# A change to a kernel

A Trainium2 kernel in Tile. Each change is traced through the code before it is run; then its result is given, and at the end why.

## The inputs

From the reference program:

~~~python
D_MODEL = 1024
BATCH = 1
SEQ = 2048
DEPTH = 1
D_MIX = 2 * D_MODEL
D_ATT = D_MIX // 2
ATT_HEAD_DIM = 64
ATT_HEADS = D_ATT // ATT_HEAD_DIM
ATT_STEPS = 128
DILATIONS = (1, 4, 16)
D_SSM = D_MIX - D_ATT
SSM_HEAD_DIM = 64
SSM_HEADS = D_SSM // SSM_HEAD_DIM
SSM_GROUPS = 2
SSM_STATE = 128
CONV_WIDTH = 4
CHUNK = 128
D_CONV = D_SSM + 2 * SSM_GROUPS * SSM_STATE
D_IN_PROJ = 4 * D_ATT + D_SSM + D_CONV + SSM_HEADS
SPLITS = (D_ATT, 2 * D_ATT, 3 * D_ATT, 4 * D_ATT, 4 * D_ATT + D_SSM, 4 * D_ATT + D_SSM + D_CONV)
NORM_EPS = 1e-5
kernel_name = 'hybrid_dilated_attn_ssd_block'
_drawn_inputs = setup_inputs
def setup_inputs(seed: int = 0) -> dict:
    key = jax.random.key(seed)
    ks = jax.random.split(key, 14)
    beta = (8.0 * DEPTH) ** -0.25
    f32 = jnp.float32
    x = jax.random.normal(ks[0], (BATCH, SEQ, D_MODEL), f32)
    col_scale = np.ones((D_IN_PROJ,), np.float32)
    col_scale[2 * D_ATT:3 * D_ATT] = beta
    col_scale[4 * D_ATT + D_SSM:4 * D_ATT + 2 * D_SSM] = beta
    w_in = jax.random.normal(ks[1], (DEPTH, D_MODEL, D_IN_PROJ), f32) * (D_MODEL ** -0.5) * jnp.asarray(col_scale)
    conv_w = jax.random.normal(ks[2], (DEPTH, CONV_WIDTH, D_CONV), f32) * (CONV_WIDTH ** -0.5)
    conv_b = 0.02 * jax.random.normal(ks[3], (DEPTH, D_CONV), f32)
    dt0 = jnp.exp(jax.random.uniform(ks[4], (DEPTH, SSM_HEADS), f32, math.log(1e-3), math.log(1e-1)))
    dt_bias = dt0 + jnp.log(-jnp.expm1(-dt0))
    a_log = jnp.log(jax.random.uniform(ks[5], (DEPTH, SSM_HEADS), f32, 1.0, 16.0))
    d_skip = 1.0 + 0.1 * jax.random.normal(ks[6], (DEPTH, SSM_HEADS), f32)
    att_norm_g = 1.0 + 0.1 * jax.random.normal(ks[7], (DEPTH, D_ATT), f32)
    ssm_norm_g = 1.0 + 0.1 * jax.random.normal(ks[8], (DEPTH, D_SSM), f32)
    w_out = jax.random.normal(ks[9], (DEPTH, D_MIX, D_MODEL), f32) * (D_MIX ** -0.5) * beta
    ln_g = 1.0 + 0.1 * jax.random.normal(ks[10], (DEPTH, D_MODEL), f32)
    ln_b = 0.02 * jax.random.normal(ks[11], (DEPTH, D_MODEL), f32)
    return {'x': x, 'w_in': w_in, 'conv_w': conv_w, 'conv_b': conv_b, 'dt_bias': dt_bias,
            'a_log': a_log, 'd_skip': d_skip, 'att_norm_g': att_norm_g, 'ssm_norm_g': ssm_norm_g,
            'w_out': w_out, 'ln_g': ln_g, 'ln_b': ln_b}
def setup_inputs(seed=0):
    import zlib
    import numpy as np
    out = dict(_drawn_inputs(seed))
    spreads = {}
    factors = {'conv_b': 3.806, 'ln_b': 2.849, 'd_skip': 2.683}
    for name, (base, spread) in spreads.items():
        noise = np.random.default_rng([zlib.crc32(name.encode()), seed]).standard_normal(out[name].shape)
        drawn = base * np.exp(spread * noise) if base else spread * noise
        out[name] = __import__('jax').numpy.asarray(drawn.astype(out[name].dtype))
    for name, factor in factors.items():
        out[name] = (out[name] * factor).astype(out[name].dtype)
    return out
~~~

## The kernel

This version passes the check below. Parts that the changes do not touch are left out, as marked.

~~~python
from contextlib import ExitStack
import numpy as np
import concourse.bass as bass
import concourse.tile as tile
from concourse import mybir
from concourse._compat import with_exitstack
F32 = mybir.dt.float32
F32R = mybir.dt.float32r
AF = mybir.ActivationFunctionType
OP = mybir.AluOpType
PSUM = bass.MemoryType.PSUM
DRAM = bass.MemoryType.DRAM
S = 2048
D = 1024
NR = 16
NJ = 128
# ... lines 17 to 22 left out
def hybrid_layer(ctx, tc, xT, xc, w52, wv, convw, convb, dtb, alog, dskp, gcol, wout,
# ... lines 24 to 28 left out
    consts = ctx.enter_context(tc.tile_pool(name="consts", bufs=1))
    dram = ctx.enter_context(tc.tile_pool(name="scr", bufs=1, space=DRAM))
    def dtile(name, shape):
        return dram.tile(shape, F32, name=name, tag=name)
# ... lines 33 to 50 left out
    ident = consts.tile([128, 128], F32, name="ident")
    one = consts.tile([128, 1], F32, name="one")
# ... lines 53 to 56 left out
    def evac(i, o, a):
        if i % 2:
            nc.vector.tensor_copy(o, a)
        else:
            nc.scalar.copy(o, a)
    LEFT = ("B11", "T1", "B21", "T2", "B22", "T4", "T3")
    with ExitStack() as c1:
        pp = c1.enter_context(tc.tile_pool(name="pp", bufs=5, space=PSUM))
        ss = c1.enter_context(tc.tile_pool(name="ss", bufs=3, space=PSUM))
        tp = c1.enter_context(tc.tile_pool(name="tp", bufs=1, reuse_waits="tile"))
        def operand(nm):
            return [tp.tile([128, 4, 512], F32R, name=f"T{nm}{x}") for x in "hl"]
# ... lines 69 to 72 left out
        ts = early.enter_context(tc.tile_pool(name="ts", bufs=1, reuse_waits="tile"))
        vp = vstage.enter_context(tc.tile_pool(name="vp", bufs=1, side="right", reuse_waits="tile"))
# ... lines 75 to 83 left out
        vw, vr, rows = {}, {}, {}
        def ask_v(pc, k, queue=nc.gpsimd):
# ... lines 86 to 93 left out
        def ask_rows(key, src, cuts=1):
            rows[key] = st = ts.tile([128, 1024], F32, name="st", bufs=5)
# ... lines 96 to 109 left out
        def v_mm(ps, pc, i, r, k, which=(0, 1, 2)):
# ... lines 111 to 133 left out
        def sums_first(k, c):
# ... lines 135 to 139 left out
            nm, o, a, b = (("T1", b11, b12, b11), ("T3", b12, b22, b12), ("T2", b22, b22, b11),
# ... lines 141 to 151 left out
        def sums_part(pool, p, k, r, c):
            b11, b12, b21, b22 = r[0][:, 0:512], r[0][:, 512:1024], r[1][:, 0:512], r[1][:, 512:1024]
            nm, o, a, b = (("T1", b11, b12, b11), ("T3", b12, b22, b12), ("T2", b22, b22, b11),
# ... lines 155 to 176 left out
        for n, (i, pc, k) in enumerate(order):
# ... lines 178 to 205 left out
        def token_side(p):
            T = []
            def step(nm):
                def f():
                    T.append([tp.tile([128, 4, 512], F32R, name=f"T{nm}{x}") for x in "hl"])
# ... lines 211 to 215 left out
        def column_load(ct0, ct1, queue=nc.gpsimd, part=False):
            q = {}
            def load(nm, ct, h):
                q[nm] = wr.tile([128, 4, 128], F32, name="wr")
                queue.dma_start(q[nm], w52[ct][:, 4 * h:4 * h + 4, :])
            def first():
                q["S1"] = wr.tile([128, 4, 128], F32, name="wr")
                load("A11", ct0, 0)
# ... lines 224 to 227 left out
        def column_side(q, save=None):
            W = []
            tt = lambda o, a, b, op=OP.subtract: nc.vector.tensor_tensor(q[o], q[a], q[b], op=op)
            def slot():
                W.append(wp.tile([128, 2, 4, 128], F32R, name="w"))
# ... lines 233 to 246 left out
        def column_reload(u, q):
            W = []
            def step(i):
# ... lines 250 to 252 left out
                else:
                    nm = {0: "A11", 2: "A12", 5: "A22"}[i]
# ... lines 255 to 265 left out
        def products(W, T, fin, to=None):
            def mm(ps, i, start=True):
                w, (th, tl) = W[i], T[i]
                for k in range(4):
                    nc.tensor.matmul(ps, w[:, 0, k], th[:, k], start=start and k == 0, stop=False,
                                     skip_group_check=not start)
                    nc.tensor.matmul(ps, w[:, 0, k], tl[:, k], start=False, stop=False,
                                     skip_group_check=not start)
                    nc.tensor.matmul(ps, w[:, 1, k], th[:, k], start=False, stop=(k == 3),
                                     skip_group_check=not start)
# ... lines 276 to 286 left out
            pa, pd, pc, pb = [pp.tile([128, 512], F32, name="pp") for _ in range(4)]
# ... lines 288 to 348 left out
        def conv_steps(U, i):
            acc, out = {}, []
            def first(c):
                acc[c] = ss.tile([128, 512], F32, name="ss")
                nc.scalar.activation(acc[c], U[:, 4 * c:4 * c + 4, :].rearrange("p s j -> p (s j)"), AF.Copy,
                                     scale=cw[:, i, 0:1])
# ... lines 355 to 357 left out
            def last(c):
                if c == 0:
                    out.append(cp.tile([128, 16, NR, 8], F32, name="co", bufs=1))
# ... lines 361 to 381 left out
        def decays(dp):
# ... lines 383 to 421 left out
            pc = ss.tile([128, 512], F32, name="ss")
            a2 = adt.rearrange("p n h -> p (n h)")
            nc.tensor.matmul(pc[:, 0:256], tri, a2, start=True, stop=True)
            nc.tensor.matmul(pc[:, 256:512], ones, a2, start=True, stop=True)
            nc.vector.tensor_copy(cs, v3(pc[:, 0:256]))
            nc.vector.tensor_tensor(een, v3(pc[:, 256:496]), cs[:, 0:15], op=OP.subtract)
            nc.scalar.activation(een, een, AF.Exp)
            nc.scalar.activation(dec, v3(pc[:, 256:496]), AF.Exp)
            yield
            pt2 = ss.tile([128, 512], F32, name="ss")
            for i in range(2):
                nc.tensor.transpose(pt2[:, i * 128:(i + 1) * 128],
                                    cs.rearrange("p n h -> p (n h)")[:, i * 128:(i + 1) * 128], ident)
# ... lines 435 to 437 left out
        def copy_v(b):
            nc.gpsimd.dma_start(d_v[1][b], dap(d_v[0], (b % 4 * 512 + b // 4 * 16) * D, [[64 * D, 8], [1, 16 * D]]))
# ... lines 440 to 453 left out
        def ssd1(A):
            n, g, xs, bc, csb = [A[k] for k in ("n", "g", "xs", "bc", "csb")]
            px = ss.tile([128, 512], F32, name="ss")
            for c in range(4):
                nc.tensor.transpose(px[:, c * 128:(c + 1) * 128], xs[:, c, :], ident)
# ... lines 459 to 461 left out
            nc.tensor.transpose(pb[:, 0:128], bc[:, 0, :], ident)
            nc.tensor.matmul(pb[:, 128:256], bc[:, 0, :], bc[:, 1, :], start=True, stop=True)
            if n < 15:
                A["bs"] = bs = [sd.tile([128, 128], F32R, name=f"bs{p}", bufs=b) for p, b in (("h", 2), ("l", 1))]
                nc.scalar.copy(bs[0], pb[:, 0:128])
# ... lines 467 to 469 left out
            for h in range(8):
                nc.scalar.activation(mt[:, h, :], csb[:, h, :], AF.Relu, scale=-1.0,
                                     bias=cs[:, n, 8 * g + h:8 * g + h + 1])
        def ssd2(A):
            n, g, csb, mt, pb = [A[k] for k in ("n", "g", "csb", "mt", "pb")]
            nc.scalar.activation(mt, mt, AF.Exp, scale=-1.0)
# ... lines 476 to 479 left out
            if n < 15:
                A["xds"] = xds = [sd.tile([128, 512], F32R, name=f"xde{p}") for p in "hl"]
                nc.scalar.copy(xds[0], A["xde"])
                nc.gpsimd.tensor_tensor(xds[1], A["xde"], xds[0].bitcast(F32), op=OP.subtract)
            if n:
                A["e2"] = e2 = sd.tile([128, 4, 128], F32, name="e2")
                ce = csb.rearrange("p (q a) l -> p q a l", a=2)
                for a in range(2):
                    nc.scalar.activation(e2[64 * a:64 * a + 64], ce[64 * a:64 * a + 64, :, a, :], AF.Exp)
# ... lines 489 to 493 left out
        def ssd4(A):
# ... lines 495 to 509 left out
            for c in range(4):
                nc.vector.scalar_tensor_tensor(xd[:, c], A["xs"][:, c], dsk[:, 4 * g + c:4 * g + c + 1],
                                               pd[:, 128 * c:128 * c + 128], op0=OP.mult, op1=OP.add)
            if n:
                nc.gpsimd.tensor_tensor(xd, xd, y, op=OP.add)
        def ssd5(A):
            n, g, xd, zt = [A[k] for k in ("n", "g", "xd", "zt")]
            if n < 15:
# ... lines 518 to 521 left out
                if n:
                    nc.vector.tensor_tensor(H[g], H[g], pst, op=OP.add)
# ... lines 524 to 540 left out
        with tc.manual_schedule(engines=QUEUES):
# ... lines 542 to 549 left out
            for n, (i, pc, k) in enumerate(order):
# ... lines 551 to 553 left out
                for f in plan.pop(n, ()):
                    f()
                if n == 42:
                    early.close()
                    wp = c1.enter_context(tc.tile_pool(name="wp", bufs=7, reuse_waits="tile"))
                    wr = c1.enter_context(tc.tile_pool(name="wr", bufs=7, reuse_waits="tile"))
# ... lines 560 to 567 left out
                if n < 7:
                    for j in range(3):
                        for r in range(8):
                            v_mm(pst[r], pc, i, r, k, (j,))
                    continue
                for r in range(8):
                    v_mm(pst[r], pc, i, r, k)
                if k == 7:
                    for r in range(8):
                        v_out(pst[r], pc, 8 * i + r)
        vstage.close()
        ev = c1.enter_context(tc.tile_pool(name="ev", bufs=6, reuse_waits="tile"))
        late = c1.enter_context(tc.tile_pool(name="late", bufs=1))
# ... lines 581 to 589 left out
        cs = late.tile([128, 16, 16], F32, name="cs")
        een = late.tile([128, 15, 16], F32, name="een")
        dec = late.tile([128, 15, 16], F32, name="dec")
        T = [T0[nm] for nm in LEFT]
# ... lines 594 to 599 left out
        def ssd_plan():
            nonlocal sd, H
            cps.close()
            sd = c1.enter_context(tc.tile_pool(name="sd", bufs=1, side="right", reuse_waits="tile"))
# ... lines 604 to 606 left out
            for i, at in enumerate(spots):
                n0 = at - count[0]
# ... lines 609 to 613 left out
        cp = cps.enter_context(tc.tile_pool(name="cpa", bufs=1, side="right", reuse_waits="tile"))
        E = mybir.EngineType
        with tc.manual_schedule(engines={E.PE, E.DVE, E.Activation, E.Pool}):
            sub = ExitStack()
            dps = decays(sub.enter_context(tc.tile_pool(name="dtp", bufs=1, side="right", reuse_waits="tile")))
# ... lines 619 to 623 left out
            for j in range(16):
                later.setdefault(35 + 4 * j // 3, []).append(lambda j=j: wout_load(16 + j))
            for j in (12, 13, 14, 19, 20, 21, 27, 33):
                later.setdefault(j, []).append(lambda: next(dps, None))
            for j in range(16):
                later.setdefault(86 + 4 * j, []).append(lambda j=j: copy_v(j))
            for j in range(8):
                later.setdefault(3 + 4 * j, []).append(lambda j=j: keep_T(f"T{j // 2 + 1}", j % 2))
            sums = sub.enter_context(tc.tile_pool(name="sums", bufs=1, side="right", reuse_waits="tile"))
            raws = {0: sums_load(sums, 1, 0)}
            for m, (ph, (kind, i)) in enumerate(jobs):
                p = ph % 2
                nT = T
# ... lines 637 to 659 left out
                elif kind == "c":
# ... lines 661 to 666 left out
                elif kind == "s":
                    fin = fin_zs(p, i)
                elif kind == "z":
# ... lines 670 to 680 left out
                products(W, T, fin, to)
                W, T, q = nW, nT, q2
                if m == 4:
                    sub.close()
                    sums = sub.enter_context(tc.tile_pool(name="wo", bufs=1, side="right", reuse_waits="tile"))
                if m == 9:
                    sub.close()
                    cps.close()
                    cp = cps.enter_context(tc.tile_pool(name="cpb", bufs=1, side="right", reuse_waits="tile"))
            while any(later.values()):
                flush()
    with ExitStack() as c2:
        qk = [c2.enter_context(tc.tile_pool(name=f"qk{i}", bufs=1, side="right", reuse_waits="tile")) for i in range(2)]
        stp = c2.enter_context(tc.tile_pool(name="stp", bufs=2, side="right", reuse_waits="tile"))
        cm_ = c2.enter_context(tc.tile_pool(name="cm", bufs=1, side="right", reuse_waits="tile"))
        psN = c2.enter_context(tc.tile_pool(name="psN", bufs=1, space=PSUM, reuse_waits="tile"))
        io = c2.enter_context(tc.tile_pool(name="io", bufs=1, reuse_waits="tile"))
        psS = c2.enter_context(tc.tile_pool(name="psS", bufs=4, space=PSUM, reuse_waits="tile"))
        psT = c2.enter_context(tc.tile_pool(name="psT", bufs=2, space=PSUM, reuse_waits="tile"))
        f2 = lambda a: a.rearrange("p r j -> p (r j)")
        f4 = lambda a: a.rearrange("p a b j -> p (a b j)")
        def load_pair(pr):
            A = {"pr": pr, "num": [], "tab": {}, "v": {}, "vs": {}}
            A["st"] = stp.tile([128, 192], F32, name="st")
            return A
        def load_x(A, x):
            t = qk[A["pr"] % 2].tile([128, NR, NJ], F32, name=x)
            nc.gpsimd.dma_start(f2(t), (d_q if x == "q" else d_k)[A["pr"]])
            A[x] = {0: t} if x == "q" else t
        def load_tab(A, d, queue=nc.sync):
            pr = A["pr"]
            tb = A["tab"][d] = io.tile([128, 2, (128, 320, 320)[d]], F32, name=f"tb{d}", bufs=1)
            c0 = (0, 128, 448)[d]
            queue.dma_start(tb, tabs[2 * pr:2 * pr + 2, :, c0:c0 + tb.shape[2]].rearrange("h p c -> p h c"))
        def load_v(A, x, d):
            o, t, c0 = int(x == "vs"), io.tile([128, 16, 128], F32, name=x, bufs=3), A["pr"] * 128
            A[x][d] = t
            if d == 0:
                for j in range(4):
                    nc.gpsimd.dma_start(t[j:128:4], dap(d_v[0], j * D + c0, [[64 * D, 32], [4 * D, 16], [1, 128]]))
            else:
                nc.gpsimd.dma_start(t[:, 0:16 - o], dap(d_v[d % 2], 64 * o * D + c0,
                                                        [[D, 128], [128 * D, 16 - o], [1, 128]]))
        def stat(A, k, d, h, blk):
            kh = 2 * k + h
            if d == 0:
                c = kh * 16 + blk
            elif d == 1:
                c = 64 + blk // 4 * 16 + kh * 4 + blk % 4
            else:
                c = 128 + kh * 16 + blk
            return A["st"][:, c:c + 1]
        def first(d, qd, b):
            return d == 0 or qd == 0 and (d == 1 or b == 0)
        def permute(A, d):
            src, t = A["q"][0], io.tile([128, 16, 128], F32, name="ex", bufs=3)
# ... lines 737 to 743 left out
                else:
                    nc.gpsimd.tensor_copy(
                        t.rearrange("p n (a r j) -> p n a r j", a=2, j=4)[:, 4 * i:4 * i + 4],
                        src.rearrange("p r (n a j) -> p n a r j", a=2, j=4)[:, 4 * i:4 * i + 4])
        def cols(d, qd, half, i):
            w = 128 if first(d, qd, 2 * i + half) else 192
            return slice(384 - w, 384) if i else slice(0, w)
        def keys(A, d, qd, bq, h, a):
            k, f = A["k"][64 * h:64 * h + 64], first(d, qd, bq)
            if d == 0:
                return k[:, 4 * qd + bq, :]
            w = 16 if d == 1 else 4
            j = 2 * w * (qd if d == 1 else 4 * qd + bq)
# ... lines 757 to 852 stand in the diff
            ps = psT.tile([128, 512], F32, name="T")
            nc.tensor.transpose(ps[0:w, 0:128], st[:, 128 * part:128 * part + w], ident)
            t = cm_.tile([128, 128], F32, name="sT", bufs=1)
            rows, j = ((slice(64, 128), 16), (slice(0, 64), 4))[part]
            if part == 0:
                nc.scalar.copy(t[0:64], ps[0:64, 0:128])
            nc.scalar.copy(t[rows].rearrange("p (r a j) -> p a r j", a=2, j=j),
                           ps[rows, 0:128].rearrange("p (a r j) -> p a r j", a=2, j=j))
            if part == 0:
                nc.sync.dma_start(dap(dst, 0, [[128, 64], [1, 128]]), t[0:64])
                for n in range(4):
                    nc.sync.dma_start(dap(dst, 4 * S + 32 * n, [[512, 16], [128, 4], [1, 32]]),
                                      t[64 + 16 * n:80 + 16 * n].rearrange("b (s j) -> b s j", j=32))
            else:
                for kh in range(4):
                    nc.sync.dma_start(dap(dst, (8 + kh) * S, [[8, 16], [128, 16], [1, 8]]),
                                      t[16 * kh:16 * kh + 16].rearrange("b (r j) -> b r j", j=8))
        def gather(A):
            cm = A["cm"] = cm_.tile([128, 3, 2, 32], F32, name="cm")
            nc.gpsimd.dma_start(cm, dap(d_st[A["pr"]], 0, [[32, 128], [2 * S, 6], [1, 32]]))
        def weights(A, part):
            m_, s_ = A["cm"][:, :, 0], A["cm"][:, :, 1]
            if part == 0:
                mm = A["mm"] = cm_.tile([128, 32], F32, name="mm")
                nc.vector.tensor_tensor(mm, m_[:, 0], m_[:, 1], op=OP.min)
                nc.vector.tensor_tensor(mm, mm, m_[:, 2], op=OP.min)
                nc.vector.tensor_tensor(m_, mm[:, None, :].to_broadcast([128, 3, 32]), m_, op=OP.subtract)
                nc.scalar.activation(m_, m_, AF.Exp)
                return
            mm = A["mm"]
            nc.vector.tensor_tensor(s_, s_, m_, op=OP.mult)
            nc.vector.tensor_tensor(mm, s_[:, 0], s_[:, 1], op=OP.add)
            nc.vector.tensor_tensor(mm, mm, s_[:, 2], op=OP.add)
            nc.vector.reciprocal(mm, mm)
            nc.vector.tensor_tensor(m_, m_, mm[:, None, :].to_broadcast([128, 3, 32]), op=OP.mult)
            nc.sync.dma_start(dap(d_wd[A["pr"]], 0, [[32, 128], [2 * S, 3], [1, 32]]), m_)
        def combine(A, k):
# ... lines 890 to 893 left out
            pu = lambda a: a.rearrange("p (n r j) -> p r n j", r=NR, j=8)
            if k in (0, 1, 3):
                d = k - k // 2
                wb = A["wb"] = cm_.tile([128, NR, NJ], F32, name="wb", bufs=3)
                for h in range(2):
                    nc.sync.dma_start(f2(wb[64 * h:64 * h + 64]),
                                      dap(d_wd[pr], (d * 2 + h) * S, [[0, 64], [1, S]]))
                eng.tensor_tensor(wb, A["num"][d], wb, op=OP.mult)
                if k == 0:
                    A["acc"] = wb
            elif k < 5:
                eng.tensor_tensor(A["wb"], A["wb"], A["acc"], op=OP.add)
                A["acc"] = A["wb"]
            elif last:
                for i in range(4):
                    u7.append(io.tile([128, 2, 2, 128], F32, name="PT", bufs=4).rearrange("p a b t -> p (a b) t"))
                    eng.tensor_tensor(u7[i].rearrange("p n (r j) -> p r n j", j=8), pv(A["acc"])[:, :, 4 * i:4 * i + 4],
                                      pv(zt7)[:, :, 4 * i:4 * i + 4], op=OP.mult)
            else:
                zt = cm_.tile([128, NR, NJ], F32, name="wb", bufs=3)
                nc.sync.dma_start(f2(zt), d_za[pr])
                u = f2(cm_.tile([128, NR, NJ], F32, name="wb", bufs=3))
                eng.tensor_tensor(pu(u), pv(A["acc"]), pv(zt), op=OP.mult)
                nc.sync.dma_start(dap(d_ua, pr * 128, [[7 * 128, 128], [128 * 7 * 128, 16], [1, 128]]),
                                  u.rearrange("p (n t) -> p n t", t=128))
        ring = {"ex": (io, 3), "v": (io, 3), "vs": (io, 3), "num": (cm_, 6), "wb": (cm_, 3)}
        ring.update({f"{x}_{i}": (qk[i], 1) for x in "qk" for i in range(2)})
        W, SP, u7, free, os_ = {}, {}, [], [], []
        def big(name, dt=F32R):
            pool, n = ring[name]
            return f2(pool.tile([128, NR, NJ], dt, name=name.split("_")[0], bufs=n))
        def load_w(e, hf, name=None):
            if name:
# ... lines 927 to 934 stand in the diff
            u = raw[n, br] = (row() if u is None else u).rearrange("p (c t) -> p c t", t=128)
            queue = nc.gpsimd if (n, br) in ((3, 1), (0, 0), (1, 0)) else nc.sync
            if br:
                for g in range(2):
                    queue.dma_start(u[:, 4 * g:4 * g + 4], d_us[g][n])
            else:
                queue.dma_start(u[:, 0:7], d_ua[n])
        def split(n, br, cs=slice(0, 8), parts=(0, 1)):
            if (n, br) not in SP:
                SP[n, br] = free.pop(0)
            u, t = raw[n, br], SP[n, br]
            if not br and cs.stop == 8:
                nc.vector.tensor_copy(u[:, 7, :], u7[n // 4][:, n % 4])
            if 0 in parts:
                nc.scalar.copy(part(t, 0)[:, cs], u[:, cs])
            if 1 in parts:
                (nc.gpsimd if (n, br) == (0, 1) else nc.vector).tensor_tensor(
                    part(t, 1)[:, cs], u[:, cs], part(t, 0)[:, cs].bitcast(F32), op=OP.subtract)
        def squares(n, br):
            u = raw.pop((n, br))
            nc.scalar.activation(u, u, AF.Square)
            tbs.append(tbs.pop(0))
            sr[n, br] = f2(io.tile([128, 2, 128], F32, name=tbs[0], bufs=1))[:, 0:128]
            nc.vector.tensor_reduce(sr[n, br], u.rearrange("p c t -> p t c"), axis=mybir.AxisListType.X, op=OP.add)
        def residual(n):
            o = O[n] = os_[n // 2][:, n % 2 * D:n % 2 * D + D] if n < 4 else O.pop(n - 4)
            (nc.gpsimd if n < 4 else nc.sync).dma_start(o, xc[n * 128:(n + 1) * 128, :])
        def scaled(n):
# ... lines 963 to 969 stand in the diff
            s = slice(hf * 512, hf * 512 + 512)
            name, pool = banks[0]
            banks.append(banks.pop(0))
            ps = pool.tile([128, 512], F32, name=name)
            for e in range(8):
                wh, wl = W[8 * br + e][:, 0, s], W[8 * br + e][:, 1, s]
                nc.tensor.matmul(ps, uh[:, e, :], wh, start=(e == 0), stop=False)
                nc.tensor.matmul(ps, uh[:, e, :], wl, start=False, stop=False)
                nc.tensor.matmul(ps, ul[:, e, :], wh, start=False, stop=(e == 7))
# ... lines 979 to 986 stand in the diff
            nc.vector.reciprocal(r, r)
            return ps
        def add(n, br, hf, ps):
            r, o = small[:, 8 * n + br:8 * n + br + 1], O[n][:, hf * 512:hf * 512 + 512]
            nc.vector.scalar_tensor_tensor(o, ps, r, o, op0=OP.mult, op1=OP.add)
        def norm(n):
            o = O[n]
            stt = small[:, 128 + 12 * (n % 2):140 + 12 * (n % 2)].rearrange("p (h c) -> p h c", h=2)
            for hf in range(2):
                nc.vector.bn_stats(stt[:, hf], o[:, hf * 512:hf * 512 + 512])
            mv = small[:, 8 * n + 2:8 * n + 4]
            nc.vector.bn_aggr(mv, stt)
            sd_ = small[:, 8 * n + 4:8 * n + 5]
            nc.scalar.activation(sd_, mv[:, 1:2], AF.Sqrt, bias=epst)
            nc.vector.reciprocal(sd_, sd_)
            rows = out[n * 128:(n + 1) * 128]
            if n == 15:
                for s in (slice(0, 512), slice(512, D)):
                    nc.vector.scalar_tensor_tensor(o[:, s], o[:, s], mv[:, 0:1], lg[:, s], op0=OP.subtract,
                                                   op1=OP.mult)
                    nc.vector.scalar_tensor_tensor(o[:, s], o[:, s], sd_, lb[:, s], op0=OP.mult, op1=OP.add)
                    nc.sync.dma_start(rows[:, s], o[:, s])
                return
            nc.vector.tensor_scalar(o, o, mv[:, 0:1], sd_, op0=OP.subtract, op1=OP.mult)
            nc.gpsimd.tensor_tensor(o, o, lg, op=OP.mult)
            nc.gpsimd.tensor_tensor(o, o, lb, op=OP.add)
            nc.sync.dma_start(rows, o)
        O = {}
        pairs = {}
        STEPS = {(0, 0, 0): (None, "v", 0, 2), (0, 0, 1): (None, "vs", 0, 2), (1, 0, 0): (0, "q", 1),
                 (1, 1, 0): (1, "k", 1), (1, 2, 0): (2, "v", 1, 0), (1, 3, 0): (3, None, 0), (2, 0, 0): (None, "v", 1, 1),
                 (2, 1, 0): (4, "vs", 1, 1), (2, 2, 0): (5, None, 0)}
# ... lines 1019 to 1033 stand in the diff
                        load_x(pairs[0], "k")
                        for k in range(3):
                            if k:
                                load_tab(pairs[0], k, nc.gpsimd)
                            load_v(pairs[0], "v", k)
# ... lines 1039 to 1060 stand in the diff
                    if at == (0, 0, 0) and pr < 7:
                        pairs[pr + 1] = load_pair(pr + 1)
                    if pr and at == (0, 3, 0):
                        load_tab(pairs[pr], 2)
                    if pr < 7 and at in ((1, 0, 0), (2, 1, 0)):
                        load_tab(pairs[pr + 1], d - 1)
                    if pr == 7 and at in ((2, 0, 1), (2, 1, 0)):
                        split(0, 1, slice(4 * qd, 4 * qd + 4), (0,))
                    if pr == 7 and at == (2, 1, 0):
                        split(0, 1, parts=(1,))
                    if at in STEPS:
                        k, x, nx, *dd = STEPS[at]
                        if pr and k is not None:
                            combine(pairs[pr - 1], k)
                        if x and pr + nx < 8 and (pr or nx):
                            if dd:
                                load_v(pairs[pr + nx], x, dd[0])
                            else:
                                load_x(pairs[pr + nx], x)
                    if at == (2, 2, 0) and pr < 7:
                        permute(pairs[pr + 1], 1)
                    if pr < 7:
                        continue
                    for e, hf, name in LOADS.get(at, ()):
                        load_w(e, hf, name)
                    if at == (2, 0, 0):
                        zt7 = cm_.tile([128, NR, NJ], F32, name="num", bufs=6)
                        nc.gpsimd.dma_start(f2(zt7), d_za[7])
                        X = big("ex", F32)
                        for j in range(2):
                            fetch_raw(j, 1, X[:, j * D:j * D + D])
                        free += [big("num"), big("num")]
            A = pairs[7]
            small = stp.tile([128, 192], F32, name="st")
            os_ += [big("k_1", F32), X]
            free.append(big("ex"))
# ... lines 1097 to 1105 left out
            ops += [(n, br) for n in range(4, 16) for br in (1, 0)]
# ... lines 1107 to 1112 left out
            for i, (k, hf) in enumerate(items):
                n, br = ops[k]
                ps = product(n, br, hf)
                adds.append((n, br, hf, ps))
# ... lines 1117 to 1119 left out
                if i == 2:
                    for j in range(2):
                        scaled(j)
                    add(*adds.pop(0))
                    add(*adds.pop(0))
                if i > 4:
                    while adds:
                        add(*adds.pop(0))
                if br == 0 and hf:
# ... lines 1129 to 1138 left out
                if i == 3:
                    for j in range(3):
                        combine(A, j)
                    load_w(0, 0, "num")
# ... lines 1143 to 1145 left out
                if i == 4:
                    for j in range(3, 6):
                        combine(A, j)
                    for e, name in enumerate(("num", "vs", "v", "wb", "num", "wb", "num")):
# ... lines 1150 to 1155 left out
                    lg, lb = lgb[:, 0:D], lgb[:, D:2 * D]
                    nc.sync.dma_start(lg, dap(lng, 0, [[0, 128], [1, D]]))
                    nc.sync.dma_start(lb, dap(lnb, 0, [[0, 128], [1, D]]))
# ... lines 1159 to 1161 left out
                    while adds:
                        add(*adds.pop(0))
                    squares(0, 0)
                    fetch_raw(2, 0)
def _tables():
# ... lines 1167 to 1169 left out
    def fill(lo, qpos, kpos, dil):
        steps = qpos - kpos
        ok = (steps >= 0) & (steps <= 128)
        for h in range(16):
            t[h, :, lo:lo + steps.shape[1]] = np.where(ok, np.float32(-8.0) * slopes[h] * (steps * dil).astype(np.float32),
# ... lines 1175 to 1177 left out
    for lo, dil, within, kw in ((128, 4, 4 * (p % 16) + p % 64 // 16, 16 * (p % 64 // 16) + 4 * (p % 4) + p % 16 // 4),
# ... lines 1179 to 1181 left out
        fill(lo, q[:, None], 64 * (p // 64)[None, :] + kw[None, :], dil)
        k = 64 * (p[:, None] // 64 + c[None, :] // 64 - 2) + kw[c % 64][None, :]
        fill(lo + 128, q[:, None], k, dil)
# ... lines 1185 to 1192 left out
def _arrays(x, w_in, conv_w, conv_b, dt_bias, a_log, d_skip, att_norm_g, ssm_norm_g, w_out, ln_g, ln_b):
    A = {}
    x0 = x[0]
    A["xT"] = x0.reshape(128, 16, 1024)[:, RR].transpose(2, 1, 0).reshape(1024, S)
    A["xc"] = x0.reshape(16, 8, 16, 1024)[:, :, RR].transpose(0, 2, 1, 3).reshape(S, 1024)
# ... lines 1198 to 1201 left out
    A["convb"] = conv_b[0].reshape(12, 128).T
    A["dtb"] = np.broadcast_to(dt_bias[0], (128, 16))
    A["alog"] = np.broadcast_to(a_log[0], (128, 16))
    A["dskp"] = np.repeat(d_skip[0].reshape(8, 2).T, 64, axis=0)
    A["gcol"] = np.concatenate([att_norm_g[0], ssm_norm_g[0]]).reshape(16, 128).T
# ... lines 1207 to 1212 left out
def kernel(**inputs):
# ... lines 1214 to 1217 left out
    args = [nc.dram_tensor(n, a.shape, mybir.dt.from_np(a.dtype), kind="ExternalInput").ap()
            for n, a in arrays.items()]
    args.append(nc.dram_tensor("out_0_dram", (S, D), F32, kind="ExternalOutput").ap())
# ... lines 1221 to 1224 left out
    return np.ascontiguousarray(got.reshape(16, 16, 8, 1024)[:, RR].transpose(0, 2, 1, 3).reshape(1, S, 1024))
~~~

## The check

Each version is built for the chip and then run in the instruction-level simulator with its race detector on. The run must end, and the outputs must be finite and agree with the reference within bounds. A version can fail by a data race, a semaphore race, a deadlock, NaN or inf, wrong values, a read of memory that it has not written, or a refusal by the build. The simulator fills memory that was never written with NaN and refuses most reads of bytes that still belong to an earlier tile. Tile gives a tile its slot at its first write; tiles of one tag take their slots in the order in which the code first writes them, while other ready work may be reordered; a deadlock over slots is found when the kernel is built. The race detector takes semaphore waits and drains, with what follows from them, as order. Queue order serves between TensorE's matmuls and transposes, except in the row-tile case below; on another engine it does not order a compute instruction's write after an earlier compute instruction's read, whatever the distance. It also counts as data races, when nothing orders them, two engines on one PSUM bank and 32-partition quadrant, reads included; two matmuls from different row tiles of one tiling mode into one bank and quadrant; and two Pool instructions in which different Q7 cores both read or both write the same 16 partitions, the cores being counted from each operand's start partition. A wait on an engine's compute instruction covers its earlier compute instructions. Most reads of SBUF or PSUM bytes last written under another tensor's name are refused, padding included.

## Change 1, to the kernel above

~~~diff
--- before.py
+++ after.py
@@ -757,96 +757,114 @@
             lo, hi = (j, j + 2 * w) if f else (j + w * (a - 2), j + w * (a + 1))
             k = k[:, 4 * bq:4 * bq + 4, lo:hi] if d == 1 else k[:, :, lo:hi]
             return k.rearrange("p r (c j) -> p c r j", j=4)
-        def scores(A, d, qd, half):
-            P = io.tile([128, 2, 512], F32, name="P", bufs=3)
+        PB = io.tile([128, 3 * D], F32, name="P")
+        turn = [0, 1]
+        def scores(A, d, qd):
+            turn.append(turn.pop(0))
+            P = PB[:, 1536 * turn[0]:1536 * turn[0] + 1536].rearrange("p (u h k) -> p u h k", u=2, h=2)
             tab = A["tab"][d]
-            sp = [psS.tile([128, 512], F32, name="S") for h in range(2)]
-            for i in range(2):
-                blk, cs = 4 * qd + 2 * i + half, cols(d, qd, half, i)
-                for h in range(2):
-                    for a in range(2):
-                        o, kv = sp[h][64 * a:64 * a + 64, cs], keys(A, d, qd, 2 * i + half, h, a)
-                        if d:
-                            o = o.rearrange("p (c r j) -> p c r j", r=kv.shape[2], j=4)
-                        nc.tensor.matmul(o, A["q"][d][64 * h:64 * h + 64, blk, 64 * a:64 * a + 64], kv,
-                                         start=True, stop=True)
-            for h in range(2):
+            sp = [[psS.tile([128, 512], F32, name="S") for h in range(2)] for u in range(2)]
+            parts = [(u, h, i, 4 * qd + 2 * i + u, cols(d, qd, u, i)) for u in range(2) for h in range(2) for i in range(2)]
+            for u in range(2):
                 for i in range(2):
-                    blk, cs = 4 * qd + 2 * i + half, cols(d, qd, half, i)
-                    t = tab[:, h, 0:128] if cs.stop - cs.start == 128 else tab[:, h, 128:320]
-                    nc.vector.tensor_tensor_reduce(P[:, h, cs], sp[h][:, cs], t, -0.125, 3.0e38, OP.add, OP.min,
-                                                   accum_out=stat(A, 0, d, h, blk))
-            for h in range(2):
-                for i in range(2):
-                    blk, cs = 4 * qd + 2 * i + half, cols(d, qd, half, i)
-                    p = P[:, h, cs]
+                    blk, cs = 4 * qd + 2 * i + u, cols(d, qd, u, i)
+                    for h in range(2):
+                        for a in range(2):
+                            o, kv = sp[u][h][64 * a:64 * a + 64, cs], keys(A, d, qd, 2 * i + u, h, a)
+                            if d:
+                                o = o.rearrange("p (c r j) -> p c r j", r=kv.shape[2], j=4)
+                            nc.tensor.matmul(o, A["q"][d][64 * h:64 * h + 64, blk, 64 * a:64 * a + 64], kv,
+                                             start=True, stop=True)
+            for u, h, i, blk, cs in parts:
+                t = tab[:, h, 0:128] if cs.stop - cs.start == 128 else tab[:, h, 128:320]
+                nc.vector.tensor_tensor_reduce(P[:, u, h, cs], sp[u][h][:, cs], t, -0.125, 3.0e38, OP.add, OP.min,
+                                               accum_out=stat(A, 0, d, h, blk))
+            def exps(lo, hi):
+                for u, h, i, blk, cs in parts[lo:hi]:
+                    p = P[:, u, h, cs]
                     nc.scalar.activation(p, p, AF.Exp, bias=stat(A, 0, d, h, blk), scale=-1.0,
                                          accum_out=stat(A, 1, d, h, blk))
-            return P
+            return P, exps
         def warm(A):
             ps = psT.tile([128, 512], F32, name="T")
             x = A["k"]
             for n in range(2):
                 nc.tensor.matmul(ps, x[:, 0, :], x[:, 4:8, :].rearrange("p r j -> p (r j)"), start=True, stop=True)
-        def transposes(d, qd, half, P):
-            tp = psT.tile([128, 2, 2, 128], F32, name="T")
-            for h in range(2):
-                for i in range(2):
-                    nc.tensor.transpose(tp[:, h, i], P[:, h, 256 * i:256 * i + 128], ident)
-            pt = io.tile([128, 2, 2, 128], F32, name="PT", bufs=4)
-            nc.vector.tensor_copy(pt, tp)
-            new = [i for i in range(2) if not first(d, qd, 2 * i + half)]
-            if not new:
-                return pt, None
-            tc_ = psT.tile([128, 2, 2, 128], F32, name="T")
-            for h in range(2):
-                nc.tensor.transpose(tc_[:, 0, h], P[:, h, 128:256], ident)
-            pc = io.tile([128, 2, 128], F32, name="PC", bufs=2)
-            rows = slice(64 * new[0], 128)
-            nc.vector.tensor_copy(pc[rows], tc_[rows, 0])
-            return pt, pc
-        def values(A, d, qd, half, pts):
-            pt, pc = pts
-            if half == 0:
-                if qd == 0:
-                    A["num"].append(cm_.tile([128, NR, NJ], F32, name="num", bufs=6))
-                A["N"] = [psN.tile([128, 512], F32, name=f"N{i}") for i in range(2)]
+        PC = io.tile([128, 2, 2, 128], F32, name="PC")
+        N = psN.tile([128, 2, 512], F32, name="N")
+        def transposes(d, qd, P):
+            pts = []
+            for u in range(2):
+                tp = psT.tile([128, 2, 2, 128], F32, name="T")
+                for h in range(2):
+                    for i in range(2):
+                        nc.tensor.transpose(tp[:, h, i], P[:, u, h, 256 * i:256 * i + 128], ident)
+                pts.append(tp)
+            new = [[i for i in range(2) if not first(d, qd, 2 * i + u)] for u in range(2)]
+            pc = None
+            if new[0]:
+                tc_ = N[:, :, 256:512].rearrange("p u (h k) -> p u h k", h=2)
+                for u in range(2):
+                    for h in range(2):
+                        nc.tensor.transpose(tc_[:, u, h], P[:, u, h, 128:256], ident)
+                pc = PC
+            for u in range(2):
+                pt = io.tile([128, 2, 2, 128], F32, name="PT", bufs=4)
+                nc.vector.tensor_copy(pt, pts[u])
+                pts[u] = pt
+            if new[0]:
+                if new[0] == new[1]:
+                    nc.vector.tensor_copy(pc, tc_)
+                else:
+                    for u in range(2):
+                        rows = slice(64 * new[u][0], 128)
+                        nc.vector.tensor_copy(pc[rows, u], tc_[rows, u])
+            return pts, pc
+        def values(A, d, qd, made):
+            pts, pc = made
+            if qd == 0:
+                A["num"].append(cm_.tile([128, NR, NJ], F32, name="num", bufs=6))
             num, v, vs = A["num"][d], A["v"][d], A["vs"].get(d)
             at = lambda bq: 4 * bq + qd if d == 1 else 4 * qd + bq
-            out = lambda i, h, lo, hi: A["N"][i][64 * h:64 * h + 64, 128 * half + lo:128 * half + hi]
-            def mm(o, l, r, start):
-                nc.tensor.matmul(o, l, r, start=start, stop=True, skip_group_check=True)
+            out = lambda b, h, lo, hi: N[64 * h:64 * h + 64, b // 2, 128 * (b % 2) + lo:128 * (b % 2) + hi]
+            begun = set()
+            def mm(b, h, lo, hi, l, r):
+                nc.tensor.matmul(out(b, h, lo, hi), l, r, start=(b // 2, h) not in begun, stop=True,
+                                 skip_group_check=True)
+                begun.add((b // 2, h))
+            for u in range(2):
+                for i in range(2):
+                    b, pt = 2 * i + u, pts[u]
+                    m = at(b)
+                    if first(d, qd, b):
+                        for h in range(2):
+                            mm(b, h, 0, 128, v[:, m, 64 * h:64 * h + 64], pt[:, h, i])
+                        continue
+                    for a in range(2):
+                        for h in range(2):
+                            w = (v, vs)[a != i][:, m - (a == i == 0 or a != i), 64 * h:64 * h + 64]
+                            mm(b, h, 64 * a, 64 * a + 64, w, pt[:, h, i, 64 * a:64 * a + 64])
+            for u in range(2):
+                for a in range(2):
+                    for i in range(2):
+                        b = 2 * i + u
+                        m, rows = at(b), slice(64 * i, 64 * i + 64)
+                        if first(d, qd, b):
+                            continue
+                        for h in range(2):
+                            w = v[rows, m - i] if a == i else vs[rows, m - 2 * i]
+                            mm(b, h, 64 * a, 64 * a + 64, w[:, 64 * h:64 * h + 64], pc[rows, u, h, 64 * a:64 * a + 64])
+            if d == 0:
+                evac(1 - qd % 2, num[:, 4 * qd:4 * qd + 4, :].rearrange("p (i b) j -> p i (b j)", i=2), N[:, :, 0:256])
+                return
             for i in range(2):
-                m = at(2 * i + half)
-                if first(d, qd, 2 * i + half):
-                    for h in range(2):
-                        mm(out(i, h, 0, 128), v[:, m, 64 * h:64 * h + 64], pt[:, h, i], half == 0)
-                    continue
-                for a in range(2):
-                    for h in range(2):
-                        w = (v, vs)[a != i][:, m - (a == i == 0 or a != i), 64 * h:64 * h + 64]
-                        mm(out(i, h, 64 * a, 64 * a + 64), w, pt[:, h, i, 64 * a:64 * a + 64], half == 0 and a == 0)
-            for a in range(2):
-                for i in range(2):
-                    m, rows = at(2 * i + half), slice(64 * i, 64 * i + 64)
-                    if first(d, qd, 2 * i + half):
-                        continue
-                    for h in range(2):
-                        w = v[rows, m - i] if a == i else vs[rows, m - 2 * i]
-                        mm(out(i, h, 64 * a, 64 * a + 64), w[:, 64 * h:64 * h + 64],
-                           pc[rows, h, 64 * a:64 * a + 64], False)
-            if half == 1:
-                for i in range(2):
-                    nm = A["N"][i][:, 0:256]
-                    if d == 0:
-                        nc.scalar.copy(f2(num[:, 4 * qd + 2 * i:4 * qd + 2 * i + 2, :]), nm)
-                    elif d == 1:
-                        o = num.rearrange("p (b s) (n a j) -> p n b a s j", b=4, a=2, j=16)[:, qd, 2 * i:2 * i + 2]
-                        nc.scalar.copy(o, nm.rearrange("p (b a s j) -> p b a s j", b=2, a=2, s=4))
-                    else:
-                        j = 8 * (4 * qd + 2 * i)
-                        nc.scalar.copy(num[:, :, j:j + 16].rearrange("p r (n j) -> p n r j", j=4),
-                                       nm.rearrange("p (n r j) -> p n r j", r=16, j=4))
+                if d == 1:
+                    o = num.rearrange("p (b s) (n a j) -> p n b a s j", b=4, a=2, j=16)[:, qd, 2 * i:2 * i + 2]
+                    nc.scalar.copy(o, N[:, i, 0:256].rearrange("p (b a s j) -> p b a s j", b=2, a=2, s=4))
+                else:
+                    j = 8 * (4 * qd + 2 * i)
+                    nc.scalar.copy(num[:, :, j:j + 16].rearrange("p r (n j) -> p n r j", j=4),
+                                   N[:, i, 0:256].rearrange("p (n r j) -> p n r j", r=16, j=4))
         def statistics(A, part):
             pr, st, dst = A["pr"], A["st"], d_st[A["pr"]]
             w = (128, 64)[part]
@@ -927,8 +945,10 @@
                 W[e] = big(name).rearrange("p (a c) -> p a c", a=2)
             s = slice(0, D) if hf is None else slice(hf * 512, hf * 512 + 512)
             nc.gpsimd.dma_start(W[e][:, :, s], d_wo[e][:, :, s])
+        at_row = [2, 0, 1]
         def row():
-            return f2(io.tile([128, 2, 512], F32, name="P", bufs=3))
+            at_row.append(at_row.pop(0))
+            return PB[:, D * at_row[0]:D * at_row[0] + D]
         def part(t, a):
             return t[:, a * D:a * D + D].rearrange("p (c t) -> p c t", t=128)
         def fetch_raw(n, br, u=None):
@@ -963,7 +983,6 @@
             nc.scalar.activation(O[n], O[n], AF.Copy, scale=ALPHA)
         raw, sr, tbs = {}, {}, ["tb1", "tb2"]
         banks = [("S", psS), ("S", psS), ("S", psS), ("S", psS), ("T", psT), ("T", psT)]
-        pns = ["N0", "N1"]
         def product(n, br, hf):
             t = SP[n, br]
             uh, ul = part(t, 0), part(t, 1)
@@ -979,8 +998,7 @@
             if hf:
                 free.append(SP.pop((n, br)))
                 return ps
-            pns.append(pns.pop(0))
-            pn = psN.tile([128, 512], F32, name=pns[0])
+            pn = N[:, br]
             nc.tensor.matmul(pn[:, 0:1], sr.pop((n, br)), one, start=True, stop=True)
             r = small[:, 8 * n + br:8 * n + br + 1]
             nc.scalar.activation(r, pn[:, 0:1], AF.Sqrt, bias=epst, scale=1.0 / D)
@@ -1019,15 +1037,14 @@
         LOADS = {(0, 0, 1): ((8, None, "k_0"), (9, None, "q_0")), (1, 0, 0): ((10, None, "ex"),),
                  (1, 1, 0): ((11, None, "vs"),), (1, 2, 0): ((12, 0, "q_1"),), (1, 3, 0): ((13, 0, "v"),),
                  (2, 1, 0): ((14, 0, "v"), (15, 0, "vs"))}
-        todo = [(pr, d, qd, half) for pr in range(8) for d in range(3) for qd in range(4) for half in range(2)]
-        pts = {}
-        TA = 2
+        todo = [(pr, d, qd) for pr in range(8) for d in range(3) for qd in range(4)]
+        made = {}
         E = mybir.EngineType
         with tc.manual_schedule(engines={E.PE, E.DVE, E.Activation, E.Pool}):
-            for i in range(len(todo) + TA + 1):
-                if i < len(todo):
-                    pr, d, qd, half = todo[i]
-                    if i == 0:
+            for n in range(len(todo) + 2):
+                if n < len(todo):
+                    pr, d, qd = todo[n]
+                    if n == 0:
                         pairs[0] = load_pair(0)
                         load_tab(pairs[0], 0, nc.gpsimd)
                         load_x(pairs[0], "q")
@@ -1039,22 +1056,28 @@
                             if k:
                                 load_v(pairs[0], "vs", k)
                         permute(pairs[0], 1)
-                    if (d, qd, half) == (0, 0, 0):
+                    if (d, qd) == (0, 0):
                         permute(pairs[pr], 2)
-                    pts[i] = scores(pairs[pr], d, qd, half)
-                    if i < 4:
+                    made[n], exps = scores(pairs[pr], d, qd)
+                    exps(0, 5)
+                    if n < 2:
                         warm(pairs[0])
-                if 0 <= i - TA < len(todo):
-                    pr, d, qd, half = todo[i - TA]
-                    pts[i - TA] = transposes(d, qd, half, pts[i - TA])
-                if i > TA:
-                    pr, d, qd, half = todo[i - TA - 1]
-                    values(pairs[pr], d, qd, half, pts.pop(i - TA - 1))
-                    if (d, qd, half) == (1, 3, 1):
-                        statistics(pairs[pr], 0)
-                    if (d, qd, half) == (2, 3, 1):
-                        statistics(pairs[pr], 1)
-                        gather(pairs[pr])
+                        warm(pairs[0])
+                if n > 1:
+                    pr, d, qd = todo[n - 2]
+                    values(pairs[pr], d, qd, made.pop(n - 2))
+                if n < len(todo):
+                    exps(5, 8)
+                if 0 < n <= len(todo):
+                    made[n - 1] = transposes(*todo[n - 1][1:], made[n - 1])
+                if n < 2:
+                    continue
+                if (d, qd) == (1, 3):
+                    statistics(pairs[pr], 0)
+                if (d, qd) == (2, 3):
+                    statistics(pairs[pr], 1)
+                    gather(pairs[pr])
+                for half in range(2):
                     at = d, qd, half
                     if pr and at in ((0, 2, 1), (0, 3, 0)):
                         weights(pairs[pr - 1], qd - 2)
~~~

### Trace

1. Hunks in order.
 - `scores`: the `P` ring (three of `[128, 2, 512]`) becomes one tile `PB`, with halves picked by `turn`. One call takes four `S` banks, and the exps move into a closure.
 - `transposes`: takes two `T` banks; its crossing block goes to `N[:, :, 256:512]`; `PC` becomes one fixed tile.
 - `values`: both halves in one call, outputs in `N[:, b // 2, ...]`, `start` taken from `begun`, evacuation changed for d=0.
 - `row`: rotates over thirds of `PB`.
 - `product`: `pn = N[:, br]`, and `pns` is gone.
 - The loop runs over quads; `at` events for both halves follow `values`.

2. Space. `PB` is 3·1024·4 = 12288 bytes, against 3·4096 before. `PC` is 2·2·128·4 = 2048, against 2·1024. `N` is 4096 bytes, two banks, against N0 and N1. PSUM: 2 + 4 (psS) + 2 (psT) = 8 banks. Nothing grows.

3. `P` indexing. 1536 = 2·2·384 per half of `PB`. `cols` gives 0:128 and 256:384 for w=128, and 0:192 and 192:384 for w=192, so 384 columns suffice. After the rotation `turn[0]` is 1 at n=0, 0 at n=1, 1 at n=2. Scores n reuses the half that transposes(n-2) read in iteration n-1. That read comes earlier in the code on the same tile, so Tile makes the DVE write wait for PE.

4. Is anything in `P` read unwritten? For d=2, qd=0 (n=8, turn 1), u=0, i=0 is `first`, so columns 128:192 are not written, yet `P[:, u, h, 128:256]` is transposed. n=6 (d=1, qd=2, turn 1) wrote all 384 columns of the same half, under the same tensor, finite. The resulting rows 0:64 of `tc_` are not copied: `rows = slice(64 * new[u][0], 128)` with `new[0] == [1]`. Block b=0 then skips the pc loop by `if first(d, qd, b): continue`. Closed.

5. `new[0]` as the test for both halves. d=0: both empty. d=1, qd=0: both empty. d=1, qd>0: both [0,1]. d=2, qd=0: [1] and [0,1]. d=2, qd>0: equal. It is never empty while `new[1]` is not.

6. Accumulation bits. `mm` sets start on the first matmul of each (bank, h). For b=0, h=0 it clears bank 0, partitions 0:64. b=1 falls in bank 0 with start False and clear bits, so it overwrites; the pc matmuls then add. b=2 opens bank 1. h=0 and h=1 use different quadrants. Does a transpose into `N[:, :, 256:512]` wipe an open sum? transposes(n-1) is issued after the whole of values(n-2) and before values(n-1); TensorE writes land in issue order, so no sum is open.

7. Row tiles. The pc matmuls contract over partitions 64i:64i+64 into bank b // 2 = (2i+u) // 2 = i, so each row tile has its own bank. Scores matmuls use row tile h and bank `sp[u][h]`. Four `S` tiles per call mean a slot keeps the same h on every trip if slots rotate; DVE's reads stand between trips in any case.

8. Bank sharing in `N`. Within iteration n: values(n-2) writes by PE, evacuation by ACT or DVE, transposes(n-1) into the upper halves by PE, then a DVE copy of `tc_`. The Trainium skill's PSUM page counts even two readers on one bank and quadrant as a collision. Here PE's transposes stand between the two readers. They must wait for the evacuation (same bank of one tensor, serialised by Tile), and the DVE copy waits for them. In iteration n+1 the matmuls of values(n-1) wait for that copy. Where no `tc_` is used, the matmuls of the next values call stand between readers. Closed by the single tensor `N`.

9. Evacuation shapes. For d=0, num `"p (i b) j -> p i (b j)"` is [128, 2, 256], and so is `N[:, :, 0:256]`; block 2i+u sits at bank i, offset 128u. It is one PSUM input read over two banks, which the skill's advanced-details page allows. The d=1 and d=2 copies use `N[:, i, 0:256]` with the old patterns.

10. Could queue orders cycle? At n, PE has scores n, values n-2, transposes n-1. Scores n needs the four `S` slots freed by the reduces of n-1, issued earlier. Values n-2 needs `PT` and `PC` copied in iteration n-1. Transposes n-1 need exps of n-1, complete in ACT's order before exps(0,5) of n. `tc_` also needs the evacuation, which on ACT follows only exps(0,5) of n, and those need scores n and its reduces, all earlier. `T` slots: both tiles are copied in the same call; warm tiles have no reader. `PT`: two written, two being read, bufs=4. No cycle.

11. Moved events. Scores(pr+1, 0, 0) now precedes event (2,2,0), so `permute(.., 2)` of a pair precedes `permute(.., 1)` for pr>0. Scores for d=1 come four trips later, so `q[1]` exists. "ex" (3 slots): at n=12 e1(0) and e2(0) exist, e2(1) takes the third, and e1(1) takes e1(0)'s, last read at n=7.
 At pr=7, `big("ex")` at n=90 takes an old slot. `X` at n=94 can take e1(7)'s, last read at n=91. Were it forced onto e2(7)'s, it would wait for scores at n=95. Does the ACT `split` of X block those scores? They need reduces 94 and transposes 93, all fed by ACT work ahead of the split. No cycle either way.

12. Other events. tb0 is reloaded at (1,0), after all d=0 scores; tb1 at (2,1); tb2 at (0,3). Statistics part 0 at (1,3), n=9, reads columns 0:128; d=2 writes only from 128 up. Part 1 at n=13 follows the exps of n=11. `q_1` at n=92 follows both permutes and the d=0 scores. X and the two `num` tiles come at half 0 of (2,0), ahead of `split` at half 1. `pr, d, qd` in the event part come from `todo[n - 2]`, and `if n < 2: continue` guards the first trips. At n=97 only values(95) and its events run.

13. `row` returns offsets 0, 1024, 2048, 0, the three-deep turn of the old ring. Overlap with the last P half is within one tensor, so it is tracked. Some `fetch_raw` calls are left out. `pn` writes one column after every quad is evacuated; its next write waits for the ACT read.

14. No fault remains. The riskiest access is `tc_` in the banks of `N`; it closes by PE's writes standing between the readers, and by `begun` opening each bank afresh. The change is forecast to pass, with leftover doubt about unseen lines and the two-bank tile.

Verdict before the run: it passes the check (chance of passing: 83 in 100).

### Result

The version passed the check. It also gave the right result on a Trainium2 chip.

## Why change 1 passed

A near version failed with a data race:

~~~text
PsumBankConflict: PSUM bank conflict (core 0): PE WRITE(N_11686) and the earlier PE WRITE(N_11686) both use PSUM bank 0, partitions 0-31, and nothing orders them: the earlier instruction is PE instruction #5767 and engine PE is only synchronized with PE instructions through #5750. PSUM collision: two Tensor Engine matmuls from different row tiles (stationary operands at SBUF partitions 0 and 64, tiling mode 64x64) write the same PSUM bank quadrant (partitions 0-63 and 0-63) without ordering. The PE array runs different row tiles of one tiling mode concurrently; on trn2 this is NRT error 1004 (PSUM_COLLISION) at 4 or more fp32 columns per matmul and silently wrong sums at 1-2 columns.
[cut]
~~~

From that version to this one (the hunks that bear on the fault; 6 others are left out):

~~~diff
--- before.py
+++ after.py
@@ -791,4 +792,5 @@
                 nc.tensor.matmul(ps, x[:, 0, :], x[:, 4:8, :].rearrange("p r j -> p (r j)"), start=True, stop=True)
         PC = io.tile([128, 2, 2, 128], F32, name="PC")
+        N = psN.tile([128, 2, 512], F32, name="N")
         def transposes(d, qd, P):
             pts = []
@@ -823,12 +825,12 @@
             if qd == 0:
                 A["num"].append(cm_.tile([128, NR, NJ], F32, name="num", bufs=6))
-            N = psN.tile([128, 4, 128], F32, name="N")
             num, v, vs = A["num"][d], A["v"][d], A["vs"].get(d)
             at = lambda bq: 4 * bq + qd if d == 1 else 4 * qd + bq
-            out = lambda b, h, lo, hi: N[64 * h:64 * h + 64, b, lo:hi]
+            out = lambda b, h, lo, hi: N[64 * h:64 * h + 64, b // 2, 128 * (b % 2) + lo:128 * (b % 2) + hi]
             begun = set()
             def mm(b, h, lo, hi, l, r):
-                nc.tensor.matmul(out(b, h, lo, hi), l, r, start=h not in begun, stop=True, skip_group_check=True)
-                begun.add(h)
+                nc.tensor.matmul(out(b, h, lo, hi), l, r, start=(b // 2, h) not in begun, stop=True,
+                                 skip_group_check=True)
+                begun.add((b // 2, h))
             for u in range(2):
                 for i in range(2):
~~~

The easiest place to break was the crossing-block loop in `values`. Its matmuls take `rows = slice(64 * i, 64 * i + 64)`, so i=0 and i=1 are different row tiles, issued back to back with no wait. The PSUM page and the message both state the rule: row tiles of one tiling mode may not write one bank and quadrant unordered, and TensorE queue order does not help.

The line that keeps it right is `N[64 * h:64 * h + 64, b // 2, ...]` over `N = psN.tile([128, 2, 512], F32, name="N")`. With `b = 2 * i + u`, `b // 2` equals i, so each row tile has its own 2 KiB bank. The starting kernel had the same protection through `A["N"][i]`.

The near version held all four blocks in `psN.tile([128, 4, 128], F32, name="N")`: 4·128·4 = 2048 bytes, one bank. Its `out` was `N[64 * h:64 * h + 64, b, lo:hi]`, so for h=0 both row tiles wrote bank 0, partitions 0-63. The message reports that: stationary operands at partitions 0 and 64, mode 64x64, both writes to `N_11686`. The pair is likely an i=0 and an i=1 matmul with the same h; the message gives no source line.

`begun` keyed by `(b // 2, h)` goes with the split: each bank needs its own first clear.

The trace in hindsight. The forecast was right. Step 7 decided it: it computed the bank as (2i+u) // 2 = i and gave each row tile its own bank, exactly what the near version lacked. Step 6 closed the clearing of bits per bank and half.



Step 7's remark on `S` slots rests on "if slots rotate", a guess backed by DVE's reads between trips. Step 13 notes left-out `fetch_raw` calls. The doubts about unseen lines and the two-bank tile are settled by the pass, for the checker and for the chip run. The closing step named `tc_` as the riskiest access; the near run shows that the crossing-block matmuls of step 7 carried the proven hazard.

To carry over. When PSUM outputs are merged into one tile, list for each bank and quadrant the start partitions of the stationary operands that write it: matmuls of one tiling mode on SBUF rows 0:64 and 64:128 issued without a wait or an explicit drain between them need separate banks or quadrants, and each bank needs its own first `start=True` per half.
